# A change to a kernel

A Trainium2 kernel in Tile. Each change is traced through the code before it is run; then its result is given, and at the end why.

## The inputs

From the reference program:

~~~python
D_MODEL = 1024
BATCH = 1
SEQ = 512
DEPTH = 1
D_MIX = D_MODEL
D_HYENA = D_MIX // 2
D_ATTN = D_MIX - D_HYENA
HEAD_DIM = 64
N_HEADS = D_ATTN // HEAD_DIM
HYENA_ORDER = 2
SHORT_CONV = 3
FILTER_EMB = 33
FILTER_BANDS = (FILTER_EMB - 1) // 2
FILTER_WIDTH = 64
N_DIRS = 2
DECAY_TARGET = 1e-2
FAST_DECAY_PCT = 0.3
SLOW_DECAY_PCT = 1.5
DILATED_PATTERNS = ((128, 1), (512, 4), (2048, 16))
D_FF = 2816
RMS_EPS = 1e-6
NEG_INF = -1e30
kernel_name = "hybrid_hyena_dilated_attn_macaron_block"
_drawn_inputs = setup_inputs
def setup_inputs(seed: int = 0) -> dict:
    key = jax.random.key(seed)
    ks = jax.random.split(key, 32)
    f32 = jnp.float32
    nrm = lambda k, shape, s: jax.random.normal(k, shape, f32) * s
    gain = lambda k, n: 1.0 + 0.02 * jax.random.normal(k, (n,), f32)
    D, F = D_MODEL, D_FF
    return {
        "x": jax.random.normal(ks[0], (BATCH, SEQ, D), f32),
        "ffn1_norm_g": gain(ks[1], D),
        "ffn1_w_gate": nrm(ks[2], (D, F), D ** -0.5),
        "ffn1_w_up": nrm(ks[3], (D, F), D ** -0.5),
        "ffn1_w_down": nrm(ks[4], (F, D), F ** -0.5),
        "mix_norm_g": gain(ks[5], D),
        "w_in": nrm(ks[6], (D, 3 * D_HYENA + 3 * D_ATTN), D ** -0.5),
        "hy_conv_w": nrm(ks[7], (SHORT_CONV, 3 * D_HYENA), SHORT_CONV ** -0.5),
        "hy_conv_b": nrm(ks[8], (3 * D_HYENA,), 0.02),
        "hy_filt_w1": nrm(ks[9], (FILTER_EMB, FILTER_WIDTH), FILTER_EMB ** -0.5),
        "hy_filt_b1": nrm(ks[10], (FILTER_WIDTH,), 0.1),
        "hy_filt_w2": nrm(ks[11], (FILTER_WIDTH, FILTER_WIDTH), FILTER_WIDTH ** -0.5),
        "hy_filt_b2": nrm(ks[12], (FILTER_WIDTH,), 0.1),
        "hy_filt_w3": nrm(ks[13], (FILTER_WIDTH, FILTER_WIDTH), FILTER_WIDTH ** -0.5),
        "hy_filt_b3": nrm(ks[14], (FILTER_WIDTH,), 0.1),
        "hy_filt_w_out": nrm(ks[15], (FILTER_WIDTH, HYENA_ORDER * N_DIRS * D_HYENA), 0.1 * FILTER_WIDTH ** -0.5),
        "hy_filt_freq": 1.0 + 0.1 * jax.random.normal(ks[16], (FILTER_WIDTH,), f32),
        "hy_filt_skip": nrm(ks[17], (HYENA_ORDER, D_HYENA), 0.5),
        "hy_out_norm_g": gain(ks[18], D_HYENA),
        "attn_out_norm_g": gain(ks[19], D_ATTN),
        "w_out": nrm(ks[20], (D_MIX, D), D_MIX ** -0.5),
        "ffn2_norm_g": gain(ks[21], D),
        "ffn2_w_gate": nrm(ks[22], (D, F), D ** -0.5),
        "ffn2_w_up": nrm(ks[23], (D, F), D ** -0.5),
        "ffn2_w_down": nrm(ks[24], (F, D), F ** -0.5),
        "final_norm_g": gain(ks[25], D),
    }
def setup_inputs(seed=0):
    import zlib
    import numpy as np
    out = dict(_drawn_inputs(seed))
    spreads = {}
    factors = {'ffn1_norm_g': 4.625,
     'hy_out_norm_g': 6.678,
     'attn_out_norm_g': 5.939,
     'ffn2_norm_g': 8.0,
     'final_norm_g': 2.796}
    for name, (base, spread) in spreads.items():
        noise = np.random.default_rng([zlib.crc32(name.encode()), seed]).standard_normal(out[name].shape)
        drawn = base * np.exp(spread * noise) if base else spread * noise
        out[name] = __import__('jax').numpy.asarray(drawn.astype(out[name].dtype))
    for name, factor in factors.items():
        out[name] = (out[name] * factor).astype(out[name].dtype)
    return out
~~~

## The kernel

This version passes the check below.

~~~python
import math
from contextlib import ExitStack
import numpy as np
import concourse.bass as bass
import concourse.tile as tile
from concourse import mybir
from concourse.masks import make_identity
from concourse._compat import with_exitstack
F32 = mybir.dt.float32
F32R = mybir.dt.float32r
AF = mybir.ActivationFunctionType
ALU = mybir.AluOpType
PSUM = bass.MemoryType.PSUM
DRAM = bass.MemoryType.DRAM
P = 128
S = 512
D = 1024
DT = D // P
FF = 2816
FT = FF // P
HALF = FT // 2
C = 512
CT = C // P
HD = 64
NH = 8
EPS = 1e-6
BIG = 1e30
PAIRS = ((0, 2), (1, 3))
EMB = 33
FW = 64
CW = 256
NG1, NGM, NGH, NGA, NG2, NGF, NCW, NCB = 0, 8, 16, 20, 24, 32, 40, 76
NCOL = 88
WR, WB, HQ, SB, UC, ZB, X1B = 2, 3, 3, 3, 3, 3, 3
TWO_PI = 2.0 * math.pi
SLOW = 1.1
class Ctx:
    pass
class Event:
    t = None
class Merge:
    def __init__(self):
        self.clk = {"P": 0.0, "V": 0.0}
        self.live = []
        self.now = 0.0
        self.n = 0
    def spawn(self, gen, prio):
        self.n += 1
        s = [prio, self.n, gen, self.now, None]
        self.live.append(s)
        self._step(s)
    def fire(self, ev):
        ev.t = self.now
    def _step(self, s):
        s[4] = next(s[2], None)
        if s[4] is None:
            self.live.remove(s)
    def run(self):
        while self.live:
            best = None
            for s in list(self.live):
                req = s[4]
                while req is not None and req[0] == "W" and req[1].t is not None:
                    s[3] = self.now = max(s[3], req[1].t)
                    self._step(s)
                    req = s[4]
                if req is None or req[0] == "W":
                    continue
                key = (max(s[3], self.clk[req[0]]), s[0], s[1])
                if best is None or key < best[0]:
                    best = (key, s)
            if best is None:
                if not self.live:
                    break
                if any(s[4][0] != "W" or s[4][1].t is not None for s in self.live):
                    continue
                raise RuntimeError("streams wait for each other")
            (start, _, _), s = best
            req = s[4]
            cost = req[1] * (SLOW if req[0] == "V" else 1.0)
            self.clk[req[0]] = start + cost
            s[3] = self.now = start + cost + (req[2] if len(req) > 2 else 0.4)
            self._step(s)
def mm3(nc, ps, lhs, rhs, start, stop):
    (lh, ll), (rh, rl) = lhs, rhs
    nc.tensor.matmul(ps, lh, rh, start=start, stop=False)
    nc.tensor.matmul(ps, lh, rl, start=False, stop=False)
    nc.tensor.matmul(ps, ll, rh, start=False, stop=stop)
def wblk(w, i, n=P):
    return w[0][:, i * n:(i + 1) * n], w[1][:, i * n:(i + 1) * n]
class Weights:
    def __init__(self, g, srcs):
        self.g, self.srcs = g, srcs
        self.raw, self.hi, self.lo, self.i = {}, {}, {}, 0
    def load(self, i):
        if i < len(self.srcs) and i not in self.raw:
            self.raw[i] = self.g.wp.tile([P, 1024], F32, tag="wr", name="wr", bufs=WR)
            self.g.nc.sync.dma_start(self.raw[i], self.srcs[i])
    def high(self, i):
        if i < len(self.srcs) and i not in self.hi:
            self.load(i)
            self.hi[i] = self.g.wp.tile([P, 1024], F32R, tag="wh", name="wh", bufs=WB)
            self.g.nc.scalar.activation(self.hi[i], self.raw[i], AF.Copy)
    def low(self, i):
        if i < len(self.srcs) and i not in self.lo:
            self.high(i)
            self.lo[i] = self.g.wp.tile([P, 1024], F32R, tag="wl", name="wl", bufs=WB)
            self.g.nc.vector.tensor_tensor(out=self.lo[i], in0=self.raw[i],
                                           in1=self.hi[i].bitcast(F32), op=ALU.subtract)
    def take(self):
        i = self.i
        self.i += 1
        for j in range(i, i + WB - 1):
            self.low(j)
        self.high(i + WB - 1)
        return self.hi[i], self.lo[i]
    def tick(self):
        self.low(self.i + WB - 2)
        for j in range(self.i + WB - 1, self.i + WB - 1 + WR):
            self.load(j)
def gained(g, src, col):
    nc = g.nc
    hi = g.wp.tile([P, S], F32R, tag="xh", name="xh", bufs=DT)
    lo = g.wp.tile([P, S], F32R, tag="xl", name="xl", bufs=DT)
    sc = g.cols[:, col:col + 1]
    nc.scalar.activation(hi, src, AF.Copy, scale=sc)
    nc.vector.scalar_tensor_tensor(out=lo, in0=src, scalar=sc, in1=hi.bitcast(F32),
                                   op0=ALU.mult, op1=ALU.subtract)
    return hi, lo
class SumSq:
    def __init__(self, g):
        self.g, self.acc, self.last = g, None, None
    def add(self, src, last=False):
        g = self.g
        if self.acc is None:
            self.acc = g.wp.tile([P, S], F32, tag="ssq", name="ssq", bufs=2)
            g.nc.scalar.activation(self.acc, src, AF.Square)
            return
        sq = g.wp.tile([P, S], F32, tag="sq", name="sq", bufs=2)
        g.nc.scalar.activation(sq, src, AF.Square)
        if last:
            self.last = sq
        else:
            g.nc.gpsimd.tensor_tensor(out=self.acc, in0=self.acc, in1=sq, op=ALU.add)
    def rstd(self, n, lag, res, m=None, ev=None, keep=True):
        g, nc = self.g, self.g.nc
        yield "V", 0.0, lag
        yield "P", 1.7
        pc = psum(g, "pc")
        parts = [t for t in (self.acc, self.last) if t is not None]
        for b in range(4):
            for i, t in enumerate(parts):
                nc.tensor.matmul(pc[:, b:b + 1], t[:, b * P:(b + 1) * P], g.ones[:, 0:1],
                                 start=i == 0, stop=i == len(parts) - 1)
        yield "V", 0.7, 2.0
        std = g.wp.tile([P, 4], F32, tag="std", name="std", bufs=2)
        nc.scalar.activation(std, pc[:, 0:4], AF.Sqrt, bias=g.eps, scale=1.0 / n)
        rc = g.wp.tile([P, 4], F32, tag="rc", name="rc", bufs=2)
        nc.vector.reciprocal(rc, std)
        dg = g.wp.tile([P, S], F32, tag="sq", name="dg", bufs=2)
        for b in range(4):
            nc.vector.tensor_scalar_mul(dg[:, b * P:(b + 1) * P], g.ident, rc[:, b:b + 1])
        yield "P", 0.9
        pb = psum(g, "pb")
        nc.tensor.matmul(pb, g.ones, dg, start=True, stop=True)
        res["rc"], res["rb"] = rc, pb
        if keep:
            yield "V", 0.0, 0.9
            res["rb"] = g.wp.tile([P, S], F32, tag="rb", name="rb", bufs=2)
            nc.scalar.copy(res["rb"], pb)
        if ev is not None:
            m.fire(ev)
def psum(g, name):
    return g.ps.tile([P, S], F32, tag="ps", name=name)
def ffn(g, m, fp, xg, nrm, nev, done):
    nc = g.nc
    evs = {}
    def evac(ft, pg, pu, ev):
        yield "W", nev
        yield "V", 2.4, 1.0
        rb = nrm["rb"]
        z = fp.tile([P, S], F32, tag="z", name="z", bufs=2)
        u = fp.tile([P, S], F32, tag="u", name="u", bufs=2)
        nc.vector.tensor_tensor(out=z, in0=pg, in1=rb, op=ALU.mult)
        nc.scalar.activation(z, z, AF.Silu)
        nc.vector.tensor_tensor(out=u, in0=pu, in1=rb, op=ALU.mult)
        nc.vector.tensor_tensor(out=u, in0=u, in1=z, op=ALU.mult)
        hi = fp.tile([P, S], F32R, tag="gh", name="gh", bufs=HALF)
        lo = fp.tile([P, S], F32R, tag="gl", name="gl", bufs=HALF)
        nc.scalar.activation(hi, u, AF.Copy)
        nc.vector.tensor_tensor(out=lo, in0=u, in1=hi.bitcast(F32), op=ALU.subtract)
        gt[ft] = (hi, lo)
        m.fire(ev)
    def devac(d, ps, last):
        yield "V", 0.7
        nc.vector.scalar_tensor_tensor(out=g.x[d], in0=ps, scalar=0.5, in1=g.x[d],
                                       op0=ALU.mult, op1=ALU.add)
        if last:
            yield "V", 0.7, 1.0
            done(d)
    gt = {}
    for h in range(2):
        for f in range(HALF):
            pgu = []
            for _ in range(2):
                yield "V", 0.0, 0.0
                wc = g.w.take()
                ps = psum(g, "pgu")
                for k in range(DT):
                    if k == 3:
                        yield "V", 1.15, 0.0
                        g.w.tick()
                    if k % 2 == 0:
                        yield "P", 1.3, 0.0
                    mm3(nc, ps, wblk(wc, k), xg[k], k == 0, k == DT - 1)
                pgu.append(ps)
            ev = evs[h, f] = Event()
            m.spawn(evac(f, *pgu, ev), 0)
        wc, used = None, 8
        for d in range(DT):
            ps = psum(g, "pd")
            for k in range(HALF):
                if used == 8:
                    yield "V", 0.0, 0.0
                    wc, used = g.w.take(), 0
                if used == 3:
                    yield "V", 1.15, 0.0
                    g.w.tick()
                if d == 0:
                    yield "W", evs[h, k]
                yield "P", 0.65, 0.0
                mm3(nc, ps, wblk(wc, used), gt[k], k == 0, k == HALF - 1)
                used += 1
            m.spawn(devac(d, ps, h == 1), 0)
def split_tab(g, pool, name, src):
    nc = g.nc
    raw = g.wp.tile([P, 1024], F32, tag="wr", name="tabraw", bufs=WR)
    nc.sync.dma_start(raw, src)
    hi = pool.tile([P, 1024], F32R, tag=name + "h", name=name + "h", bufs=1)
    lo = pool.tile([P, 1024], F32R, tag=name + "l", name=name + "l", bufs=1)
    nc.scalar.activation(hi, raw, AF.Copy)
    nc.vector.tensor_tensor(out=lo, in0=raw, in1=hi.bitcast(F32), op=ALU.subtract)
    return hi, lo
def sin_layer(g, pool, out, ps, n, b, fr):
    nc = g.nc
    a = pool.tile([P, S], F32, tag="ff", name="fa", bufs=1)
    t = pool.tile([P, S], F32, tag="dec", name="ft", bufs=1)
    nc.vector.tensor_scalar(out=a[:n], in0=ps[:n], scalar1=b, scalar2=fr, op0=ALU.add, op1=ALU.mult)
    magic = 12582912.0
    nc.vector.tensor_scalar(out=t[:n], in0=a[:n], scalar1=1.0 / TWO_PI, scalar2=magic,
                            op0=ALU.mult, op1=ALU.add)
    nc.vector.tensor_scalar_add(t[:n], t[:n], -magic)
    c1 = 6.28125
    c2 = float(np.float32(np.round((TWO_PI - c1) * 2.0 ** 21) / 2.0 ** 21))
    c3 = float(np.float32(TWO_PI - c1 - c2))
    for c in (c1, c2, c3):
        nc.vector.scalar_tensor_tensor(out=a[:n], in0=t[:n], scalar=-c, in1=a[:n],
                                       op0=ALU.mult, op1=ALU.add)
    nc.vector.tensor_scalar(out=a[:n], in0=a[:n], scalar1=3.1415925, scalar2=-3.1415925,
                            op0=ALU.min, op1=ALU.max)
    nc.scalar.activation(out[:n], a[:n], AF.Sin)
def filters(g, pool, tpool, a):
    nc = g.nc
    yield "V", 2.3, 6.0
    g.ftab = split_tab(g, tpool, "ftab", a["ftab"])
    g.itab = split_tab(g, tpool, "itab", a["itab"])
    fq = pool.tile([P, 4], F32, tag="fq", name="fq", bufs=1)
    nc.sync.dma_start(fq, a["fcol"])
    zt = pool.tile([P, S], F32, tag="fr", name="zt", bufs=1)
    nc.sync.dma_start(zt[:EMB], a["zpos"])
    w1 = pool.tile([P, FW], F32, tag="w1", name="w1", bufs=1)
    nc.sync.dma_start(w1[:EMB], a["fw1"])
    w2 = pool.tile([P, 3 * FW], F32, tag="w2", name="w2", bufs=1)
    nc.sync.dma_start(w2[:FW], a["fw23"])
    yield "P", 0.9
    ps = psum(g, "pf")
    nc.tensor.matmul(ps[:FW], w1[:EMB], zt[:EMB], start=True, stop=True)
    yield "V", 4.0, 6.0
    h1 = pool.tile([P, S], F32, tag="fr", name="h1", bufs=1)
    sin_layer(g, pool, h1, ps, FW, fq[:FW, 1:2], fq[:FW, 0:1])
    yield "P", 0.9
    ps = psum(g, "pf")
    nc.tensor.matmul(ps[:FW], w2[:FW, 0:FW], h1[:FW], start=True, stop=True)
    yield "V", 4.0, 6.0
    h2 = pool.tile([P, S], F32, tag="fr", name="h2", bufs=1)
    sin_layer(g, pool, h2, ps, FW, fq[:FW, 2:3], fq[:FW, 0:1])
    yield "P", 0.9
    ps = psum(g, "pf")
    nc.tensor.matmul(ps, w2[:FW, FW:3 * FW], h2[:FW], start=True, stop=True)
    yield "V", 4.0, 6.0
    h3 = pool.tile([P, S], F32, tag="fr", name="h3", bufs=1)
    sin_layer(g, pool, h3, ps, P, fq[:, 3:4], fq[:, 0:1])
    yield "V", 1.0, 2.0
    nc.vector.memset(h3[FW:P, 0:1], 0.0)
    hs = [pool.tile([P, S], F32R, tag=f"hd{i}", name=f"hd{i}", bufs=1) for i in range(4)]
    nc.scalar.activation(hs[0], h3, AF.Copy)
    nc.vector.tensor_tensor(out=hs[1], in0=h3, in1=hs[0].bitcast(F32), op=ALU.subtract)
    for i in range(2):
        nc.scalar.copy(hs[2 + i][0:FW], hs[i][0:FW].bitcast(F32))
        nc.scalar.mul(hs[2 + i][FW:P], hs[i][FW:P].bitcast(F32), -1.0)
    for o in range(2):
        wr = pool.tile([P, C], F32, tag="fr", name="fwr", bufs=1)
        nc.sync.dma_start(wr, a["fwo"][o])
        yield "V", 0.0, 4.0
        wh = pool.tile([P, C], F32R, tag="fwh", name="fwh", bufs=1)
        wl = pool.tile([P, C], F32R, tag="fwl", name="fwl", bufs=1)
        yield "V", 0.6, 1.0
        nc.scalar.activation(wh, wr, AF.Copy)
        nc.vector.tensor_tensor(out=wl, in0=wr, in1=wh.bitcast(F32), op=ALU.subtract)
        sk = pool.tile([P, C], F32, tag="fr", name="sk", bufs=1)
        nc.sync.dma_start(sk[0:1], a["skip"][:, o * C:(o + 1) * C])
        acc = {}
        for r in range(4):
            dec = pool.tile([P, C], F32, tag="dec", name="dec", bufs=1)
            nc.sync.dma_start(dec, a["decay"][r])
            for i in range(2):
                yield "P", 0.65
                ps = psum(g, "pf")
                b = slice(r * P, (r + 1) * P)
                mm3(nc, ps, (hs[2 * i][:, b], hs[2 * i + 1][:, b]), (wh, wl), True, True)
                yield "V", 1.2, 1.2
                f = pool.tile([P, C], F32, tag="ff", name="ff", bufs=1)
                nc.vector.tensor_tensor(out=f, in0=ps, in1=dec, op=ALU.mult)
                if r == 0 and i == 0:
                    nc.vector.scalar_tensor_tensor(out=f[0:1], in0=sk[0:1], scalar=1.0 / 512.0,
                                                   in1=f[0:1], op0=ALU.mult, op1=ALU.add)
                fh = pool.tile([P, C], F32R, tag="fh", name="fh", bufs=1)
                fl = pool.tile([P, C], F32R, tag="fl", name="fl", bufs=1)
                nc.scalar.activation(fh, f, AF.Copy)
                nc.vector.tensor_tensor(out=fl, in0=f, in1=fh.bitcast(F32), op=ALU.subtract)
                for ii in ((i,) if r % 2 == 0 else (i, 1 - i)):
                    yield "P", 0.65
                    ps = psum(g, "pf")
                    t = slice((2 * r + ii) * P, (2 * r + ii + 1) * P)
                    mm3(nc, ps, (g.ftab[0][:, t], g.ftab[1][:, t]), (fh, fl), True, True)
                    yield "V", 0.6
                    hp = lambda n: pool.tile([P, C], F32, tag="H", name="H" + n, bufs=8)
                    if r in (0, 1):
                        acc[r, i, ii] = hp("a")
                        nc.scalar.copy(acc[r, i, ii], ps)
                        continue
                    d = acc[r - 2, i, ii]
                    if i == ii:
                        s = acc[i, ii, r - 2, "s"] = hp("s") if r == 2 else d
                        nc.vector.tensor_tensor(out=s, in0=d, in1=ps, op=ALU.add)
                    if i != ii or r == 2:
                        nc.vector.tensor_tensor(out=d, in0=d, in1=ps, op=ALU.subtract)
        hd = g.hdram[o]
        def put(row, slot, src):
            for h in range(2):
                nc.sync.dma_start(hd[row, h][:, slot * CW:(slot + 1) * CW], src[:, h * CW:(h + 1) * CW])
        for i, row, slot, op, u, v in (
                (0, 0, 0, ALU.add, (0, 0, 0, "s"), (0, 0, 1, "s")),
                (1, 1, 1, ALU.add, (1, 1, 0, "s"), (1, 1, 1, "s")),
                (0, 0, 1, ALU.subtract, (0, 0, 0, "s"), (0, 0, 1, "s")),
                (1, 2, 1, ALU.subtract, (1, 1, 0, "s"), (1, 1, 1, "s")),
                (0, 3, 0, ALU.add, (0, 0, 0), (1, 0, 1)),
                (1, 4, 1, ALU.add, (0, 1, 1), (1, 1, 0)),
                (0, 3, 1, ALU.subtract, (0, 0, 0), (1, 0, 1)),
                (1, 4, 0, ALU.subtract, (1, 1, 0), (0, 1, 1))):
            yield "V", 0.6, 2.0
            ho = pool.tile([P, C], F32, tag=("ff", "dec")[i], name="ho", bufs=1)
            nc.vector.tensor_tensor(out=ho, in0=acc[u], in1=acc[v], op=op)
            put(row, slot, ho)
            if row in (1, 2):
                hn = pool.tile([P, C], F32, tag="hn", name="hn", bufs=1)
                nc.scalar.mul(hn, ho, -1.0)
                put(row, 0, hn)
def conv_tile(g, pool, ps, ft, out):
    nc = g.nc
    u = pool.tile([P, S], F32, tag="ur", name="ur", bufs=3)
    nc.vector.tensor_tensor(out=u, in0=ps, in1=g.nm["rb"], op=ALU.mult)
    w = [g.cols[:, NCW + 12 * i + ft:NCW + 12 * i + ft + 1] for i in range(3)]
    nc.scalar.activation(out, u, AF.Identity, scale=w[1], bias=g.cols[:, NCB + ft:NCB + ft + 1])
    for i, (o0, o1, u0) in ((0, (128, 512, 0)), (0, (1, 128, 384)),
                            (2, (0, 384, 128)), (2, (384, 511, 1))):
        nc.vector.scalar_tensor_tensor(out=out[:, o0:o1], in0=u[:, u0:u0 + o1 - o0], scalar=w[i],
                                       in1=out[:, o0:o1], op0=ALU.mult, op1=ALU.add)
def split_to(g, hi, lo, src):
    g.nc.scalar.activation(hi, src, AF.Copy)
    g.nc.vector.tensor_tensor(out=lo, in0=src, in1=hi.bitcast(F32), op=ALU.subtract)
def to_time(g, srcs, pr):
    ps = psum(g, "ptr")
    for rr in range(2):
        for c in range(2):
            b = PAIRS[pr][rr]
            g.nc.tensor.transpose(ps[:, rr * CW + c * P: rr * CW + (c + 1) * P],
                                  srcs[c][:, b * P:(b + 1) * P], g.ident)
    return ps
def spectrum(g, pool, z, hsrc, half, m, free, freed):
    nc, v = g.nc, g.nc.vector
    tt = lambda o, a, b, op: v.tensor_tensor(out=o, in0=a, in1=b, op=op)
    ADD, SUB, MUL = ALU.add, ALU.subtract, ALU.mult
    xt = lambda n: pool.tile([P, 2 * CW], F32, tag="X", name="X" + n, bufs=8)
    lo_, hi_ = slice(0, CW), slice(CW, 2 * CW)
    def fwd(r):
        zz = z[r % 2]
        b = slice((r // 2) * CW, (r // 2 + 1) * CW)
        ps = psum(g, "pfw")
        for i in range(2):
            t = slice((2 * r + i) * P, (2 * r + i + 1) * P)
            mm3(nc, ps[:, i * CW:(i + 1) * CW], (g.ftab[0][:, t], g.ftab[1][:, t]),
                (zz[0][:, b], zz[1][:, b]), True, True)
        return ps
    yield "P", 1.3
    p0, p2 = fwd(0), fwd(2)
    yield "W", free
    yield "V", 1.2
    d, s = xt("d"), xt("s")
    nc.scalar.copy(d, p0)
    tt(s, d, p2, ADD)
    tt(d, d, p2, SUB)
    yield "P", 1.3
    p1, p3 = fwd(1), fwd(3)
    yield "V", 1.3
    t, e = xt("t"), xt("e")
    nc.scalar.copy(t, p1)
    tt(e, t, p3, SUB)
    tt(t, t, p3, ADD)
    def hload(row):
        h = pool.tile([P, 2 * CW], F32, tag="hq", name="hq", bufs=HQ)
        nc.sync.dma_start(h, hsrc[row, half])
        return h
    v3 = lambda x: x.rearrange("p (i c) -> p i c", i=2)
    swap = lambda x: v3(x)[:, ::-1, :]
    h02 = hload(0)
    y = {}
    for q, op in ((0, ADD), (2, SUB)):
        hi = hload(1 + q // 2)
        yield "V", 2.4
        x = xt("x")
        tt(x, s, t, op)
        m1, m2 = xt("m1"), xt("m2")
        tt(v3(m1), v3(x), h02[:, (q // 2) * CW:(q // 2 + 1) * CW].unsqueeze(1).to_broadcast([P, 2, CW]), MUL)
        tt(v3(m2), swap(x), v3(hi), MUL)
        tt(m1, m1, m2, ADD)
        y[q] = m1
    ha, hb = hload(3), hload(4)
    yield "V", 1.2
    xa = xt("xa")
    tt(v3(xa), v3(d), swap(e), ADD)
    tt(v3(d), v3(d), swap(e), SUB)
    xb = d
    yield "V", 1.8
    m1, m2 = xt("m1"), xt("m2")
    tt(m1, xa, ha, MUL)
    tt(v3(m2), swap(xb), v3(hb), MUL)
    tt(m1, m1, m2, ADD)
    ya = m1
    yield "V", 1.8
    m1, m2 = xt("m1"), xt("m2")
    tt(v3(m1), v3(xb), swap(ha), MUL)
    tt(v3(m2), swap(xa), swap(hb), MUL)
    tt(m1, m1, m2, SUB)
    yb = m1
    yield "V", 1.2
    f, p = xt("f"), xt("p")
    tt(f, y[0], y[2], ADD)
    tt(p, ya, yb, ADD)
    def parts(a, b):
        out = []
        for op in (ADD, SUB):
            s = xt("so")
            tt(v3(s), v3(a), b, op)
            sh = pool.tile([P, 2 * CW], F32R, tag="Sh", name="Sh", bufs=SB)
            nc.scalar.activation(sh, s, AF.Copy)
            out.append((s, sh))
        yield "V", 1.2, 0.2
        res = []
        for s, sh in out:
            sl = pool.tile([P, 2 * CW], F32R, tag="Sl", name="Sl", bufs=SB)
            tt(sl, s, sh.bitcast(F32), SUB)
            res.append(tuple((sh[:, b], sl[:, b]) for b in (lo_, hi_)))
        return res
    yield "V", 1.2
    s0, s2 = yield from parts(f, v3(p))
    yield "S", 0, {0: s0, 2: s2}
    yield "V", 1.2
    tt(y[0], y[0], y[2], SUB)
    tt(ya, ya, yb, SUB)
    yield "V", 1.2
    s1, s3 = yield from parts(y[0], swap(ya))
    m.fire(freed)
    yield "S", 1, {1: s1, 3: s3}
def back(g, sp, pr):
    ps = psum(g, "pbk")
    for rr in range(2):
        r = PAIRS[pr][rr]
        for i in range(2):
            t = slice((2 * r + i) * P, (2 * r + i + 1) * P)
            mm3(g.nc, ps[:, rr * CW:(rr + 1) * CW], (g.itab[0][:, t], g.itab[1][:, t]),
                sp[r][i], i == 0, i == 1)
    return ps
class Mixer:
    def __init__(self, g, m, hp, mid, xg):
        self.g, self.m, self.hp, self.mid, self.xg = g, m, hp, mid, xg
        self.conv = {}
        self.nev = Event()
        self.cev = [Event() for _ in range(12)]
        self.zev = [[Event() for _ in range(2)] for _ in range(2)]
        self.x1ev = [Event() for _ in range(2)]
        self.z = [[None, None], [None, None]]
        self.x1 = [[None, None], [None, None]]
        self.yh = [None] * 4
        self.qk = {}
        self.v = [None] * 4
        self.ssh = SumSq(g)
        self.lock = [Event() for _ in range(5)]
        self.lock[0].t = 0.0
    def proj(self, fts):
        g, nc = self.g, self.g.nc
        for ft in fts:
            yield "V", 0.0, 0.0
            wc = g.w.take()
            ps = psum(g, "pp")
            for k in range(DT):
                if k == 3:
                    yield "V", 1.15, 0.0
                    g.w.tick()
                if k % 2 == 0:
                    yield "P", 1.3, 0.0
                mm3(nc, ps, wblk(wc, k), self.xg[k], k == 0, k == DT - 1)
            self.m.spawn(self.evac(ft, ps), 2)
    def evac(self, ft, ps):
        g, nc = self.g, self.g.nc
        yield "W", self.nev
        if ft < 12:
            yield "V", 0.6, 1.0
            out = (self.hp.tile([P, S], F32, tag="uc", name="uc", bufs=UC) if ft < 8 else
                   self.mid.tile([P, S], F32, tag="yh", name="yh", bufs=4))
            yield "V", 1.6
            conv_tile(g, self.hp, ps, ft, out)
            self.conv[ft] = out
            self.m.fire(self.cev[ft])
            return
        yield "V", 0.65
        t = self.mid.tile([P, S], F32, tag="qk", name="qk", bufs=8)
        if ft < 16:
            nc.vector.scalar_tensor_tensor(out=t, in0=ps, scalar=-0.125, in1=g.nm["rb"],
                                           op0=ALU.mult, op1=ALU.mult)
        else:
            nc.vector.tensor_tensor(out=t, in0=ps, in1=g.nm["rb"], op=ALU.mult)
        self.qk[ft] = t
    def vproj(self):
        g, nc = self.g, self.g.nc
        pv = [psum(g, "pv") for _ in range(4)]
        for c in range(4):
            yield "V", 0.0, 0.0
            wc = g.w.take()
            for k in range(2):
                if k == 1:
                    yield "V", 1.15, 0.0
                    g.w.tick()
                kt = 2 * c + k
                for b in range(4):
                    if b % 2 == 0:
                        yield "P", 1.3, 0.0
                    s = slice(b * P, (b + 1) * P)
                    mm3(nc, pv[b], (self.xg[kt][0][:, s], self.xg[kt][1][:, s]), wblk(wc, k, C),
                        kt == 0, kt == DT - 1)
        yield "W", self.nev
        for b in range(4):
            self.v[b] = self.mid.tile([P, S], F32, tag="v", name="v", bufs=4)
            nc.scalar.activation(self.v[b], pv[b], AF.Copy, scale=g.nm["rc"][:, b:b + 1])
    def gemms(self):
        yield from self.proj(range(0, 4))
        yield from self.proj(range(4, 8))
        yield from self.vproj()
        yield from self.proj(range(12, 20))
        yield from self.proj(range(8, 12))
    def times(self, half, first):
        g, hp = self.g, self.hp
        src = []
        for c in range(2):
            ft = (0 if first else 4) + 2 * half + c
            yield "W", self.cev[ft]
            src.append(self.conv[ft])
        for pr in range(2):
            yield "P", 0.9
            ps = to_time(g, src, pr)
            yield "V", 0.6
            if first:
                zh = hp.tile([P, S], F32R, tag="zh", name="zh", bufs=ZB)
                zl = hp.tile([P, S], F32R, tag="zl", name="zl", bufs=ZB)
                split_to(g, zh, zl, ps)
                self.z[half][pr] = (zh, zl)
                self.m.fire(self.zev[half][pr])
            else:
                t = hp.tile([P, S], F32, tag="x1", name="x1", bufs=X1B)
                g.nc.scalar.copy(t, ps)
                self.x1[half][pr] = t
        if not first:
            self.m.fire(self.x1ev[half])
    def chain(self, half):
        g, nc, hp = self.g, self.g.nc, self.hp
        yield "W", self.zev[half][0]
        yield "W", self.zev[half][1]
        zn = [None, None]
        for req in spectrum(g, hp, self.z[half], g.hdram[0], half, self.m,
                            self.lock[half], self.lock[half + 1]):
            if req[0] != "S":
                yield req
                continue
            _, pr, sp = req
            yield "P", 1.3
            ps = back(g, sp, pr)
            yield "W", self.x1ev[half]
            yield "V", 0.6
            f = hp.tile([P, S], F32, tag="ur", name="zf", bufs=3)
            nc.vector.tensor_tensor(out=f, in0=ps, in1=self.x1[half][pr], op=ALU.mult)
            yield "V", 0.6
            zh = hp.tile([P, S], F32R, tag="zh", name="zh", bufs=ZB)
            zl = hp.tile([P, S], F32R, tag="zl", name="zl", bufs=ZB)
            split_to(g, zh, zl, f)
            zn[pr] = (zh, zl)
        yt = [None, None]
        for req in spectrum(g, hp, zn, g.hdram[1], half, self.m,
                            self.lock[half + 2], self.lock[half + 3]):
            if req[0] != "S":
                yield req
                continue
            _, pr, sp = req
            yield "P", 1.3
            ps = back(g, sp, pr)
            yield "V", 0.1, 0.8
            yt[pr] = hp.tile([P, S], F32, tag="ur", name="yt", bufs=3)
            nc.scalar.copy(yt[pr], ps)
        for c in range(2):
            yield "W", self.cev[8 + 2 * half + c]
            yield "P", 0.9
            ps = psum(g, "pyt")
            for b in range(4):
                nc.tensor.transpose(
                    ps[:, b * P:(b + 1) * P],
                    yt[b % 2][:, (b // 2) * CW + c * P:(b // 2) * CW + (c + 1) * P], g.ident)
            yield "V", 0.6
            t = self.conv[8 + 2 * half + c]
            nc.vector.tensor_tensor(out=t, in0=ps, in1=t, op=ALU.mult)
            self.yh[2 * half + c] = t
            self.ssh.add(t)
class Attention:
    def __init__(self, g, m, vp, mid, mx, a):
        self.g, self.m, self.vp, self.mid, self.mx, self.a = g, m, vp, mid, mx, a
        self.ya = [None] * 4
        self.ssa = SumSq(g)
        self.vev, self.pev = Event(), [Event() for _ in range(4)]
        self.hev = [Event() for _ in range(NH)]
        self.tev = [Event() for _ in range(NH)]
        self.st = {}
    def prep_v(self):
        vp = self.vp
        self.vh, self.vl = [], []
        for b in range(4):
            yield "V", 0.6, 0.8
            vh = vp.tile([P, S], F32R, tag="uc" if b < 3 else "hq", name="vh", bufs=3)
            vl = vp.tile([P, S], F32R, tag="x1" if b < 3 else "hq", name="vl", bufs=3)
            split_to(self.g, vh, vl, self.mx.v[b])
            self.vh.append(vh)
            self.vl.append(vl)
        self.m.fire(self.vev)
    def prep_qk(self):
        nc, vp = self.g.nc, self.vp
        for pr in range(4):
            if pr > 0:
                yield "W", self.hev[2 * pr - 2]
            q, k = self.mx.qk[12 + pr], self.mx.qk[16 + pr]
            qs, kh, kl = ([vp.tile([P, S], F32R, tag="zl" if e else "zh", name=f"{n}{e}", bufs=ZB)
                           for e in range(2)] for n in ("qs", "kh", "kl"))
            for e in range(2):
                mm, o = slice(e * HD, (e + 1) * HD), slice((1 - e) * HD, (2 - e) * HD)
                yield "V", 1.2, 1.2
                nc.scalar.activation(qs[e][mm], q[mm], AF.Copy)
                nc.scalar.activation(kh[e][mm], k[mm], AF.Copy)
                nc.vector.tensor_tensor(out=qs[e][o], in0=q[mm], in1=qs[e][mm].bitcast(F32),
                                        op=ALU.subtract)
                nc.vector.tensor_tensor(out=kl[e][mm], in0=k[mm], in1=kh[e][mm].bitcast(F32),
                                        op=ALU.subtract)
                nc.gpsimd.dma_start(kh[e][o], kh[e][mm])
                nc.gpsimd.dma_start(kl[e][o], kl[e][mm])
            yield "V", 0.0, 3.0
            self.st[pr] = (qs, kh, kl)
            self.m.fire(self.pev[pr])
    def head(self, h):
        g, nc, vp, a = self.g, self.g.nc, self.vp, self.a
        pr, e = h // 2, h % 2
        if h > 1:
            yield "W", self.tev[h - 2]
        yield "W", self.pev[pr]
        qs, kh, kl = (t[e] for t in self.st[pr])
        pes, dgs = [None] * 4, vp.tile([P, S], F32, tag="ur", name="dga", bufs=3)
        left = [4]
        ev = Event()
        def soft(b, ps, pe):
            yield "V", 0.6, 1.0
            mn = vp.tile([P, 1], F32, tag="mn", name="mn", bufs=8)
            nc.vector.tensor_tensor_reduce(out=pe, in0=ps, in1=pe, scale=1.0, scalar=3e38,
                                           op0=ALU.add, op1=ALU.min, accum_out=mn)
            dn = vp.tile([P, 1], F32, tag="dn", name="dn", bufs=8)
            nc.scalar.activation(pe, pe, AF.Exp, bias=mn, scale=-1.0, accum_out=dn)
            yield "V", 0.25
            nc.vector.reciprocal(dn, dn)
            nc.vector.tensor_scalar_mul(dgs[:, b * P:(b + 1) * P], g.ident, dn)
            pes[b] = pe
            left[0] -= 1
            if left[0] == 0:
                self.m.fire(ev)
        tiles = [vp.tile([P, S], F32, tag="X", name="pe", bufs=8) for _ in range(4)]
        for b, pe in enumerate(tiles):
            nc.sync.dma_start(pe, a["negb"][h, b])
        yield "V", 0.0, 3.0
        for b, pe in enumerate(tiles):
            yield "P", 0.43, 0.0
            ps = psum(g, "pqk")
            lq = qs[:, b * P:(b + 1) * P]
            nc.tensor.matmul(ps, lq, kh, start=True, stop=False)
            nc.tensor.matmul(ps, lq, kl, start=False, stop=True)
            self.m.spawn(soft(b, ps, pe), h)
        self.m.fire(self.hev[h])
        yield "W", ev
        yield "W", self.vev
        po = psum(g, "po")
        def trans(j):
            ps = psum(g, "ppt")
            for b in range(4):
                nc.tensor.matmul(ps[:, b * P:(b + 1) * P], pes[b][:, j * P:(j + 1) * P],
                                 dgs[:, b * P:(b + 1) * P], start=True, stop=True)
            return ps
        for j in range(4):
            yield "P", 0.9
            ps = trans(j)
            if j == 3:
                self.m.fire(self.tev[h])
            yield "V", 0.6, 0.6
            th = vp.tile([P, S], F32R, tag="Sh", name="th", bufs=SB)
            tl = vp.tile([P, S], F32R, tag="Sl", name="tl", bufs=SB)
            split_to(g, th, tl, ps)
            yield "P", 0.65
            vs = slice(pr * P, (pr + 1) * P)
            mm3(nc, po, (self.vh[j][:, vs], self.vl[j][:, vs]), (th, tl), j == 0, j == 3)
        yield "V", 0.1, 0.8
        if e == 0:
            self.ya[pr] = self.mid.tile([P, S], F32, tag="qk", name="ya", bufs=8)
        t = self.ya[pr]
        mm = slice(e * HD, (e + 1) * HD)
        nc.scalar.copy(t[mm], po[mm])
        if e == 1:
            self.ssa.add(t, last=pr == 3)
            self.yag[pr] = gained(g, t, NGA + pr)
            self.m.fire(self.aev[pr])
    def out(self, done):
        g, m, vp = self.g, self.m, self.vp
        nc = g.nc
        self.yag, self.aev = [None] * 4, [Event() for _ in range(4)]
        yhg = []
        for i, t in enumerate(self.mx.yh):
            yield "V", 0.7
            yhg.append(gained(g, t, NGH + i))
        rh, ra, hev, aev = {}, {}, Event(), Event()
        m.spawn(self.mx.ssh.rstd(C, 1.0, rh, m, hev), 20)
        def evac(d, ps, r, ev, last):
            yield "W", ev
            yield "V", 1.2
            t = vp.tile([P, S], F32, tag="hq", name="wt", bufs=HQ)
            nc.vector.tensor_tensor(out=t, in0=ps, in1=r["rb"], op=ALU.mult)
            nc.vector.tensor_tensor(out=g.x[d], in0=g.x[d], in1=t, op=ALU.add)
            if last:
                done(d)
        for part in range(2):
            yg, r, ev = (yhg, rh, hev) if part == 0 else (self.yag, ra, aev)
            for d in range(DT):
                if d % 2 == 0:
                    yield "V", 0.0, 0.0
                    wc = g.w.take()
                else:
                    yield "V", 1.15, 0.0
                    g.w.tick()
                ps = psum(g, "pw")
                for k in range(CT):
                    if part and d == 0:
                        yield "W", self.aev[k]
                    yield "P", 0.65, 0.0
                    mm3(nc, ps, wblk(wc, 4 * (d % 2) + k), yg[k], k == 0, k == CT - 1)
                if part and d == 0:
                    m.spawn(self.ssa.rstd(C, 1.0, ra, m, aev), 0)
                m.spawn(evac(d, ps, r, ev, part == 1), 0)
@with_exitstack
def body(ctx: ExitStack, tc: tile.TileContext, a: dict, out: bass.AP):
    nc = tc.nc
    g = Ctx()
    g.nc = nc
    pool = lambda n, **k: tc.tile_pool(name=n, bufs=1, **k)
    over = dict(reuse_waits="tile")
    g.ps = ctx.enter_context(tc.tile_pool(name="ps", bufs=8, space=PSUM))
    g.wp = ctx.enter_context(pool("wp"))
    dp = ctx.enter_context(pool("dp", space=DRAM))
    g.hdram = [dp.tile([5, 2, P, 2 * CW], F32, tag=f"hd{o}", name=f"hdram{o}") for o in range(2)]
    g.w = Weights(g, [w for n in "1" for w in ffn_weights(a, n)] + mixer_weights(a)
                  + [w for n in "2" for w in ffn_weights(a, n)])
    g.x = [g.wp.tile([P, S], F32, tag=f"x{d}", name=f"x{d}") for d in range(DT)]
    g.cols = g.wp.tile([P, NCOL], F32, tag="cols", name="cols")
    nc.scalar.dma_start(g.cols, a["cols"])
    g.w.load(0)
    for d in range(DT):
        (nc.scalar if d % 2 else nc.sync).dma_start(g.x[d], a["xT"][d])
    g.w.load(1)
    warm = g.wp.tile([P, 1], F32, tag="warm", name="warm")
    nc.gpsimd.memset(warm, 0.0)
    nc.scalar.activation(warm, warm, AF.Silu)
    g.ident = g.wp.tile([P, P], F32, tag="ident", name="ident")
    make_identity(nc, g.ident)
    g.ones = g.wp.tile([P, P], F32, tag="ones", name="ones")
    nc.vector.memset(g.ones, 1.0)
    g.eps = g.wp.tile([P, 1], F32, tag="eps", name="eps")
    nc.vector.memset(g.eps, EPS)
    right = ExitStack()
    tp = right.enter_context(pool("tp", side="right", **over))
    with pool("f1", **over) as fp, pool("fl", side="right", **over) as flp:
        xg, ss = [], SumSq(g)
        g.w.low(0)
        for d in range(DT):
            xg.append(gained(g, g.x[d], NG1 + d))
        m = Merge()
        n1, nev, ssm = {}, Event(), SumSq(g)
        def norm1():
            for d in range(DT):
                yield "V", 0.0, 1.2
                ss.add(g.x[d])
            yield from ss.rstd(D, 1.5, n1, m, nev)
        xgm = []
        def done1(d):
            ssm.add(g.x[d], last=d == DT - 1)
            xgm.append(gained(g, g.x[d], NGM + d))
        m.spawn(ffn(g, m, fp, xg, n1, nev, done1), 1)
        m.spawn(norm1(), 0)
        m.spawn(filters(g, flp, tp, a), 2)
        m.run()
    mid = right.enter_context(pool("mid", side="right", **over))
    with pool("m1", **over) as hp:
        mx = Mixer(g, m, hp, mid, xgm)
        gem = mx.gemms()
        m.spawn(gem, 5)
        g.nm = {}
        m.spawn(ssm.rstd(D, 3.0, g.nm, m, mx.nev), 0)
        for half in range(2):
            m.spawn(mx.times(half, True), 3)
            m.spawn(mx.chain(half), half)
            m.spawn(mx.times(half, False), 4)
        m.run()
        ss2 = SumSq(g)
        vp = hp
        at = Attention(g, m, vp, mid, mx, a)
        x2 = []
        def done(d):
            ss2.add(g.x[d], last=d == DT - 1)
            x2.append(gained(g, g.x[d], NG2 + d))
        m.spawn(at.prep_v(), 0)
        m.spawn(at.prep_qk(), 0)
        m.spawn(at.out(done), 20)
        for h in range(NH):
            m.spawn(at.head(h), h)
        m.run()
    right.close()
    with pool("f2", **over) as fp:
        ss3 = SumSq(g)
        n2, nev, n3 = {}, Event(), {}
        o = [None] * DT
        def done2(d):
            ss3.add(g.x[d], last=d == DT - 1)
            if d < DT - 1:
                nc.scalar.activation(g.x[d], g.x[d], AF.Copy, scale=g.cols[:, NGF + d:NGF + d + 1])
        m.spawn(ffn(g, m, fp, x2, n2, nev, done2), 1)
        m.spawn(ss2.rstd(D, 2.0, n2, m, nev), 0)
        m.run()
        m.spawn(ss3.rstd(D, 1.0, n3, keep=False), 0)
        m.run()
        for d in range(DT):
            o = fp.tile([P, S], F32, tag="z" if d % 2 else "u", name="o", bufs=2)
            if d < DT - 1:
                nc.vector.tensor_tensor(out=o, in0=g.x[d], in1=n3["rb"], op=ALU.mult)
            else:
                nc.vector.scalar_tensor_tensor(out=o, in0=g.x[d], scalar=g.cols[:, NGF + d:NGF + d + 1],
                                               in1=n3["rb"], op0=ALU.mult, op1=ALU.mult)
            (nc.sync if d % 2 else nc.scalar).dma_start(out[d], o)
def ffn_weights(a, n):
    for h in range(2):
        for f in range(h * HALF, (h + 1) * HALF):
            yield a[f"w{n}g"][f]
            yield a[f"w{n}u"][f]
        for c in range(HALF):
            yield a[f"w{n}d"][h * HALF + c]
def mixer_weights(a):
    win = lambda r: [a["win"][i] for i in r]
    return (win(range(0, 8)) + [a["winv"][c] for c in range(4)] + win(range(12, 20))
            + win(range(8, 12)) + [a["wout"][c] for c in range(8)])
def _order():
    return np.concatenate([np.arange(P) * 4 + r for r in range(4)])
def _constants():
    f = np.float32
    t = _order()
    k = np.arange(P)
    fwd = np.zeros((P, 8, P))
    inv = np.zeros((P, 8, P))
    for r in range(4):
        th = 2 * np.pi * ((2 * k[None, :] + 1) * (4 * np.arange(P)[:, None] + r) % 2048) / 2048
        fwd[:, 2 * r], fwd[:, 2 * r + 1] = np.cos(th), -np.sin(th)
        inv[:, 2 * r], inv[:, 2 * r + 1] = np.cos(th).T, -np.sin(th).T
    step = np.arange(S, dtype=f) / f(S - 1)
    lin = step.copy()
    lin[-1] = 1.0
    bands = (EMB - 1) // 2
    bs = np.arange(bands, dtype=f) / f(bands - 1)
    fr = f(1e-4) * (f(1.0) - bs) + f(bands - 1) * bs
    fr[-1] = bands - 1
    w = (f(2.0 * math.pi) * np.arange(S, dtype=f)) / f(S)
    ang = (fr[None, :] * w[:, None]).astype(f)
    z = np.concatenate([lin[:, None], np.cos(ang), -np.sin(ang)], axis=1).astype(f)
    lo, hi = math.log(1e-2) / 1.5, math.log(1e-2) / 0.3
    cs = np.arange(C, dtype=f) / f(C - 1)
    deltas = f(lo) * (f(1.0) - cs) + f(hi) * cs
    deltas[-1] = hi
    decay = np.exp(-lin[:, None] * np.abs(deltas)[None, :]).astype(f) / f(512.0)
    rel = np.abs(t[:, None] - t[None, :])
    mult = (rel <= 64) * 1 + ((rel % 4 == 0) & (rel <= 256)) * 1 + ((rel % 16 == 0) & (rel <= 1024)) * 1
    negb = np.empty((NH, S, S), f)
    for h in range(NH):
        slope = 2.0 ** (-8.0 * (h + 1) / NH)
        negb[h] = np.where(mult > 0, slope * rel - np.log(np.maximum(mult, 1)), BIG)
    return {
        "ftab": fwd.reshape(P, 8 * P).astype(f), "itab": inv.reshape(P, 8 * P).astype(f),
        "zpos": np.ascontiguousarray(z[t].T), "decay": decay[t].reshape(4, P, C),
        "negb": negb.reshape(NH, 4, P, S),
    }
def _layout(i):
    n = {k: np.asarray(v) for k, v in i.items()}
    t = _order()
    o = dict(_constants())
    o["xT"] = n["x"][0][t].T.reshape(DT, P, S)
    def stationary(w):
        k, m = w.shape
        return w.reshape(k // P, P, m // P, P).transpose(2, 1, 0, 3)
    def down(w):
        b = w.reshape(2, HALF, P, DT, P).transpose(0, 3, 1, 2, 4)
        b = b.reshape(2 * DT * HALF // 8, 8, P, P)
        return b.transpose(0, 2, 1, 3).reshape(-1, P, 1024)
    for f in ("1", "2"):
        o[f"w{f}g"] = stationary(n[f"ffn{f}_w_gate"]).reshape(FT, P, 1024)
        o[f"w{f}u"] = stationary(n[f"ffn{f}_w_up"]).reshape(FT, P, 1024)
        o[f"w{f}d"] = down(n[f"ffn{f}_w_down"])
    o["win"] = stationary(n["w_in"][:, :5 * C]).reshape(20, P, 1024)
    o["winv"] = n["w_in"][:, 5 * C:].reshape(4, 2, P, C).transpose(0, 2, 1, 3).reshape(4, P, 1024)
    wo = n["w_out"].reshape(2, CT, P, DT // 2, 2, P).transpose(0, 3, 2, 4, 1, 5)
    o["wout"] = wo.reshape(DT, P, 1024)
    col = lambda v: v.reshape(-1, P).T
    o["cols"] = np.concatenate(
        [col(n[k]) for k in ("ffn1_norm_g", "mix_norm_g", "hy_out_norm_g", "attn_out_norm_g",
                             "ffn2_norm_g", "final_norm_g")]
        + [col(n["hy_conv_w"][j]) for j in range(3)] + [col(n["hy_conv_b"])], axis=1)
    o["fcol"] = np.stack([np.concatenate([n[k], n[k]]) for k in
                          ("hy_filt_freq", "hy_filt_b1", "hy_filt_b2", "hy_filt_b3")], axis=1)
    o["fw1"] = n["hy_filt_w1"]
    o["fw23"] = np.concatenate([n["hy_filt_w2"], n["hy_filt_w3"], n["hy_filt_w3"]], axis=1)
    o["fwo"] = n["hy_filt_w_out"].reshape(FW, 2, 2, C).transpose(1, 2, 0, 3).reshape(2, P, C)
    o["skip"] = n["hy_filt_skip"].reshape(1, 2 * C)
    return {k: np.ascontiguousarray(v) for k, v in o.items()}
def kernel(**inputs):
    import concourse.bacc as bacc
    from concourse.bass_utils import run_bass_kernel_spmd
    arrays = _layout(inputs)
    nc = bacc.Bacc("TRN2", target_bir_lowering=False, num_devices=1)
    aps = {k: nc.dram_tensor(k, v.shape, mybir.dt.from_np(v.dtype), kind="ExternalInput").ap()
           for k, v in arrays.items()}
    out = nc.dram_tensor("out", (DT, P, S), F32, kind="ExternalOutput").ap()
    with tile.TileContext(nc) as tc:
        body(tc, aps, out)
    r = run_bass_kernel_spmd(nc, [arrays], core_ids=[0])
    got = np.asarray(r.results[0]["out"]).reshape(D, S).T
    y = np.empty((1, S, D), np.float32)
    y[0, _order()] = got
    return y
~~~

## The check

Each version is built for the chip and then run in the instruction-level simulator with its race detector on. The run must end, and the outputs must be finite and agree with the reference within bounds. A version can fail by a data race, a semaphore race, a deadlock, NaN or inf, wrong values, a read of memory that it has not written, or a refusal by the build. The simulator fills memory that was never written with NaN and refuses most reads of bytes that still belong to an earlier tile. Tile gives a tile its slot at its first write; tiles of one tag take their slots in the order in which the code first writes them, while other ready work may be reordered; a deadlock over slots is found when the kernel is built.

## Change 1, to the kernel above

~~~diff
--- before.py
+++ after.py
@@ -115,8 +115,10 @@
         self.high(i + WB - 1)
         return self.hi[i], self.lo[i]
     def tick(self):
-        self.low(self.i + WB - 2)
-        for j in range(self.i + WB - 1, self.i + WB - 1 + WR):
+        i = self.i
+        yield "V", 1.15
+        self.low(i + WB - 2)
+        for j in range(i + WB - 1, i + WB - 1 + WR):
             self.load(j)
 def gained(g, src, col):
     nc = g.nc
@@ -203,13 +205,11 @@
         for f in range(HALF):
             pgu = []
             for _ in range(2):
-                yield "V", 0.0, 0.0
                 wc = g.w.take()
                 ps = psum(g, "pgu")
                 for k in range(DT):
                     if k == 3:
-                        yield "V", 1.15, 0.0
-                        g.w.tick()
+                        m.spawn(g.w.tick(), 0)
                     if k % 2 == 0:
                         yield "P", 1.3, 0.0
                     mm3(nc, ps, wblk(wc, k), xg[k], k == 0, k == DT - 1)
@@ -221,17 +221,16 @@
             ps = psum(g, "pd")
             for k in range(HALF):
                 if used == 8:
-                    yield "V", 0.0, 0.0
                     wc, used = g.w.take(), 0
                 if used == 3:
-                    yield "V", 1.15, 0.0
-                    g.w.tick()
+                    m.spawn(g.w.tick(), 0)
                 if d == 0:
                     yield "W", evs[h, k]
                 yield "P", 0.65, 0.0
                 mm3(nc, ps, wblk(wc, used), gt[k], k == 0, k == HALF - 1)
                 used += 1
             m.spawn(devac(d, ps, h == 1), 0)
+            print("ffn down",h,d,m.clk)
 def split_tab(g, pool, name, src):
     nc = g.nc
     raw = g.wp.tile([P, 1024], F32, tag="wr", name="tabraw", bufs=WR)
@@ -299,6 +298,7 @@
         nc.scalar.copy(hs[2 + i][0:FW], hs[i][0:FW].bitcast(F32))
         nc.scalar.mul(hs[2 + i][FW:P], hs[i][FW:P].bitcast(F32), -1.0)
     for o in range(2):
+        print("FILT",o,g.m.clk,g.m.now)
         wr = pool.tile([P, C], F32, tag="fr", name="fwr", bufs=1)
         nc.sync.dma_start(wr, a["fwo"][o])
         yield "V", 0.0, 4.0
@@ -510,13 +510,11 @@
     def proj(self, fts):
         g, nc = self.g, self.g.nc
         for ft in fts:
-            yield "V", 0.0, 0.0
             wc = g.w.take()
             ps = psum(g, "pp")
             for k in range(DT):
                 if k == 3:
-                    yield "V", 1.15, 0.0
-                    g.w.tick()
+                    self.m.spawn(g.w.tick(), 0)
                 if k % 2 == 0:
                     yield "P", 1.3, 0.0
                 mm3(nc, ps, wblk(wc, k), self.xg[k], k == 0, k == DT - 1)
@@ -545,12 +543,10 @@
         g, nc = self.g, self.g.nc
         pv = [psum(g, "pv") for _ in range(4)]
         for c in range(4):
-            yield "V", 0.0, 0.0
             wc = g.w.take()
             for k in range(2):
                 if k == 1:
-                    yield "V", 1.15, 0.0
-                    g.w.tick()
+                    self.m.spawn(g.w.tick(), 0)
                 kt = 2 * c + k
                 for b in range(4):
                     if b % 2 == 0:
@@ -769,11 +765,9 @@
             yg, r, ev = (yhg, rh, hev) if part == 0 else (self.yag, ra, aev)
             for d in range(DT):
                 if d % 2 == 0:
-                    yield "V", 0.0, 0.0
                     wc = g.w.take()
                 else:
-                    yield "V", 1.15, 0.0
-                    g.w.tick()
+                    self.m.spawn(g.w.tick(), 0)
                 ps = psum(g, "pw")
                 for k in range(CT):
                     if part and d == 0:
@@ -819,7 +813,7 @@
         g.w.low(0)
         for d in range(DT):
             xg.append(gained(g, g.x[d], NG1 + d))
-        m = Merge()
+        m = g.m = Merge()
         n1, nev, ssm = {}, Event(), SumSq(g)
         def norm1():
             for d in range(DT):
@@ -833,7 +827,7 @@
         m.spawn(ffn(g, m, fp, xg, n1, nev, done1), 1)
         m.spawn(norm1(), 0)
         m.spawn(filters(g, flp, tp, a), 2)
-        m.run()
+        m.run(); print("CLK",m.clk)
     mid = right.enter_context(pool("mid", side="right", **over))
     with pool("m1", **over) as hp:
         mx = Mixer(g, m, hp, mid, xgm)
@@ -845,7 +839,7 @@
             m.spawn(mx.times(half, True), 3)
             m.spawn(mx.chain(half), half)
             m.spawn(mx.times(half, False), 4)
-        m.run()
+        m.run(); print("CLK",m.clk)
         ss2 = SumSq(g)
         vp = hp
         at = Attention(g, m, vp, mid, mx, a)
@@ -858,7 +852,7 @@
         m.spawn(at.out(done), 20)
         for h in range(NH):
             m.spawn(at.head(h), h)
-        m.run()
+        m.run(); print("CLK",m.clk)
     right.close()
     with pool("f2", **over) as fp:
         ss3 = SumSq(g)
@@ -870,9 +864,9 @@
                 nc.scalar.activation(g.x[d], g.x[d], AF.Copy, scale=g.cols[:, NGF + d:NGF + d + 1])
         m.spawn(ffn(g, m, fp, x2, n2, nev, done2), 1)
         m.spawn(ss2.rstd(D, 2.0, n2, m, nev), 0)
-        m.run()
+        m.run(); print("CLK",m.clk)
         m.spawn(ss3.rstd(D, 1.0, n3, keep=False), 0)
-        m.run()
+        m.run(); print("CLK",m.clk)
         for d in range(DT):
             o = fp.tile([P, S], F32, tag="z" if d % 2 else "u", name="o", bufs=2)
             if d < DT - 1:
~~~

### Trace

**Step 1. The diff, hunk by hunk.**
- `Weights.tick`: becomes a generator. It fixes `i = self.i`, yields `"V", 1.15`, then does `low(i + 1)`, `load(i + 2)`, `load(i + 3)`. Tags `wr` (2 slots), `wh`, `wl` (3 each).
- `ffn`, gate/up loop: the `"V", 0.0` before `take()` and the `"V", 1.15` before `tick()` go. The tick becomes a spawned stream of priority 0.
- `ffn`, down loop: the same, plus a print.
- `filters`: a print of `g.m.clk` and `g.m.now`.
- `proj`, `vproj`: both V yields go, and the tick is spawned.
- `Attention.out`: both V yields per `d` go, and the tick is spawned. PSUM tag `ps` (8 slots) is touched through `pw`.
- `body`: `g.m = Merge()`, and prints.

**Step 2. New names.** `g.m` is set before `filters` is spawned, and `clk` and `now` exist from `Merge.__init__`. `self.m` exists in `Mixer` and `Attention`, and `m` is a parameter of `ffn`. Every `tick()` caller now hands it to `spawn`, so none is left as an unrun generator. No new operand reaches any engine.

**Step 3. Does a late tick break weight order?** `spawn` calls `_step`, so `i` is captured at once. After `take` of n, i = n+1 and the tick emits `low(n+2)`, `load(n+3)`, `load(n+4)`. `take(n)` has already emitted up to `load(n+2)`, so loads stay contiguous.
- If `take(n+1)` comes first, it emits `low(n+2)` and `high(n+3)`, which loads n+3. The late tick then adds only n+4. The dictionaries make repeats no-ops.
- Slots: `load(n+4)` needs raw n+2, whose `low` is emitted before it. `high(n+2)` needs the slot of n-1, whose matmuls are all emitted before `take(n)`.

The weight ring holds. Past the end of the list, `i < len(self.srcs)` guards.

**Step 4. Order of appended lists.** `xgm` and `x2` are appended as `devac` or `evac` streams finish. These have equal priority and rising `n`. The smaller `d` has the smaller time, or wins the tie on `n`, so index order is kept.

**Step 5. What the removed yields did.** They made the PE-heavy streams visit the V clock, and between tiles they left the `"P"` queue. Without them a stream asks only for P with lag 0.0. `Merge` does not model PSUM slots. The question is whether eight `ps` tiles can be emitted whose evacuation needs a `ps` tile emitted later.

**Step 6. First FFN.** Each `pgu` tile costs 4 × 1.3 = 5.2 of P, and its evacuation waits on `nev`. `norm1` has priority 0 against 1. Eight V steps of lag 1.2 give 9.6, plus 1.5 gives about 11.1 for `pc`. `pb` follows near 17. By then about four `pgu` tiles are out, so with `pc`, `pb` and a `pf` that is under eight. `norm1` wins ties. No cycle here. The second FFN's `rstd` also has priority 0.

**Step 7. Mixer.** `ssm.rstd` has priority 0 against 5 for `gemms`. It reaches `pc` after lag 3.0 and `pb` about 5 later, so two or three `pp` tiles precede them. No cycle appears.

**Step 8. `Attention.out`, the streams.** It is spawned with `m.spawn(at.out(done), 20)`. After four `yield "V", 0.7` it runs `m.spawn(self.mx.ssh.rstd(C, 1.0, rh, m, hev), 20)`. This rstd has the same priority 20 and a larger `n`. In the same step `out` now goes straight on to `wc = g.w.take()` and `yield "P", 0.65, 0.0`.

Time from the start of this phase: `prep_v`, `prep_qk` and `out` share V, and the fourth gained step ends with `out` at about 9.19.
- `out` takes P at 9.19 to 9.84.
- rstd takes its V step at 9.19 and asks P from 10.19.
- `out` takes P at 9.84 to 10.49.
- At 10.49 both ask P. `out` has s[3] = 10.49 = clk, and rstd has max(10.19, 10.49) = 10.49. The key is `(max(s[3], self.clk[req[0]]), s[0], s[1])`: equal start, equal priority, smaller `n` wins. `out` wins.

**Step 9. Does rstd ever win a later tie?** After each `out` step, s[3] and clk["P"] are the same sum, as the lag is 0.0. When a head (priority 0 to 7) advances P, both streams again start at clk["P"]. So `out` wins every time until it leaves the P queue. Part 0 contains no `"W"`: `if part and d == 0` is false. The spawned ticks and evacs are other streams. `out` therefore emits all 8 × 4 matmul groups, tiles `pw0` to `pw7`, and stops only at part 1's `yield "W", self.aev[k]`. rstd's `pc` is emitted after `pw7`'s first write. The exact start times do not matter, because the tie holds for any offset.

Before the change, `out` asked `"V", 1.15` at odd `d`, which put its s[3] past clk["P"] and let rstd in after one or two tiles.

**Step 10. The slots.** Part 0's `evac` waits on `hev`, then reads `r["rb"]`, the copy of `pb`. `pb` needs `dg`, which needs `rc`, which reads `pc`. So none of `pw0` to `pw7` can be released before `pc` and `pb` are written. Tag `ps` has `bufs=8`, and its tiles take slots in code order. Once `pw7` is placed, all eight slots hold `pw` tiles, and `pc` needs a ninth. If a head's `po` is held among them, the jam comes earlier, since its `ppt` tiles need slots too. `pc` waits for a `pw` release, the release waits for the evac, and the evac waits for `pc`. Reordering other ready work cannot help.

**Step 11. Does the generator stage stop first?** No. Once `out` waits on one of part 1's `aev[k]`, rstd gets P and the Python streams finish. The cycle is only in the slots, and the build's scheduling meets it.

**Step 12. Weighing.** The weight ring, the names and the list orders close. The PSUM cycle in `out` follows from a deterministic tie rule and does not depend on chip timing. The forecast is a deadlock over `ps` slots, found at the build.

Verdict before the run: it deadlocks (chance of passing: 5 in 100).

### Result

The version deadlocked.

~~~text
DeadlockException: Deadlock detected!
Tile pe_4872 (needed by I-4876, InstDMACopy from kernel.py::705) is waiting for a slot of tag 'X' of pool 'm1' (bufs=8); all of that tag's slots are held by pe_4595, pe_4596, pe_4597, pe_4598, pe_4604, pe_4605, pe_4606, pe_4607.
Tile qs0_4947 (needed by I-4956, InstActivation from kernel.py::668) is waiting for a slot of tag 'zh' of pool 'm1' (bufs=3); all of that tag's slots are held by kh0_4669, kl0_4671, qs0_4667.
Tile qs1_4948 (needed by I-4992, InstActivation from kernel.py::668) is waiting for a slot of tag 'zl' of pool 'm1' (bufs=3); all of that tag's slots are held by kh1_4670, kl1_4672, qs1_4668.
Tile ppt_4866 (needed by I-4867, InstMatmult from kernel.py::721) is waiting for a slot of tag 'ps' of pool 'ps' (bufs=8); all of that tag's slots are held by po_4749, po_4800, pw_4626, pw_4639, pw_4716, pw_4739, pw_4782, pw_4825.
Tile wh_5011 (needed by I-5012, InstActivation from kernel.py::103) is waiting for a slot of tag 'wh' (without tag= or offset=, a tile's tag is its name) of pool 'wp' (bufs=3); all of that tag's slots are held by wh_4714, wh_4780, wh_4899.
Tile wr_5638 (needed by I-5639, InstDMACopy from kernel.py::98) is waiting for a slot of tag 'wr' (without tag= or offset=, a tile's tag is its name) of pool 'wp' (bufs=2); all of that tag's slots are held by wr_4831, wr_5006.
If the tiles on a line above must be live at the same time, raise bufs= for their tag or give some of them another tag.
  line 967, in kernel: with tile.TileContext(nc) as tc:
~~~

## Trying a fix

Steps 8 to 10 found it, in the earlier form of step 10: po_4749, po_4800 and six pw tiles hold all of ps, so ppt_4866 starves. The repair must let the rstd feeding hev win the P ties; its priority decides that, so the spawned ticks stay.

~~~diff
--- before.py
+++ after.py
@@ -753,5 +753,5 @@
             yhg.append(gained(g, t, NGH + i))
         rh, ra, hev, aev = {}, {}, Event(), Event()
-        m.spawn(self.mx.ssh.rstd(C, 1.0, rh, m, hev), 20)
+        m.spawn(self.mx.ssh.rstd(C, 1.0, rh, m, hev), 0)
         def evac(d, ps, r, ev, last):
             yield "W", ev
~~~

With priority 0 against 20, rstd wins equal starts on P, so pc and pb should come after about one and three pw tiles. With two or three po tiles that leaves slots. Once rb exists, the pw evacuations need no later ps tile, even where V delays their emission. Every other rstd already has priority 0. The remaining risk is V contention delaying pb, or a second jam in the unreached second FFN; both look small. Chance of passing: 85 in 100.

The patched version passed the check.

The pass confirms the cause and shows that no second jam followed in the second FFN or elsewhere in the check; the patched version was not run on a chip. The patch cures the fault and keeps every spawned tick. Winning the P ties is one repair, not the only one: in the first kernel `out` leaves the P queue at its V yields instead. It gives up nothing of the change, only the equal rank of that rstd with `out`. The counts of `pw` tiles before `pc` and `pb` remain estimates that the run did not print.

## Why change 1 failed

The deciding rule, that a tag's tiles take slots in code order, is the check's; the tie rule that set this order is the `key` in `Merge.run`. The message does not name `pc`: only six of the eight `pw` tiles are placed, so `pc`, which the tie rule puts after all eight, stands behind `ppt_4866`. In the first kernel the V yields in `out` let rstd in. Priority 0 now does that work: `pc` and `pb` come early enough that the waiting `pw` and `po` tiles no longer fill the tag.

On a chip. The build stops while the instructions are being ordered, so no program exists and nothing reaches a chip.

The trace in hindsight. The forecast was right. Steps 8 and 9 decided it: the equal start on P, won by `out` on `n`.

Step 1 miscounts in `Attention.out`: each `d` had one V yield, chosen by its parity, not both.

Step 10 is false in its main count: "all eight slots hold `pw` tiles, and `pc` needs a ninth". The message shows `po` tiles among the holders, and a `ppt` tile waiting. The step's own later sentence, on a head's `po` making the jam come earlier, is what happened.

The result bears out step 11's claim that Python finishes first: the failure is Tile's slot deadlock, not `streams wait for each other`. The patched version keeps the spawned ticks and passes, which supports steps 3, 6 and 7.

To carry over. When a change to a generator-based emitter can alter instruction order, as removed yields do, recheck its tie-breaks: where producing what an evacuation waits for itself needs tiles of the same tag, those tiles must come in code order before the waiting tiles, with those of other streams, fill the tag's slots.
